# Mixer layer step: gated delta rule, spatial gating, memory attention, merge

A Trainium2 kernel in Tile, and a series of changes to it. Each change is traced through the code, then its result is given.

The kernel norms 1024 prompt tokens and 8 sample tokens, projects them with fp32 weights and activations split into high and low F32R parts, and runs the delta-rule, spatial and memory-attention branches before merging them. TensorE accumulates the products in PSUM tiles of the tags `pj`, `tp` and `dl`. VectorE and ScalarE evacuate and transform them, and DMAs load weights, states and spilled tiles. Slower work is written as Python generators held in `Streams`; `mm3` calls `tick()` after every sixth matmul, which emits the next steps of those generators between the matmuls. Tile sets all waits and hands a tag's slot on only when every access of its earlier tile is done, while `tc.manual_schedule()` keeps the written order.

## The inputs

The reference program's inputs, by name, type and shape:

~~~text
x_prompt: float32 [1, 1024, 1024]
x_sample: float32 [8, 1, 1024]
cache_mem_k: float32 [1, 8, 256, 4, 128]
cache_mem_v: float32 [1, 8, 256, 4, 128]
state_delta: float32 [1, 8, 4, 128, 128]
state_conv: float32 [1, 8, 3, 1536]
mem_prompt: float32 [1, 256, 1024]
norm_g: float32 [1, 1024]
w_in: float32 [1, 1024, 7688]
conv_w: float32 [1, 4, 1536]
a_log: float32 [1, 4]
dt_bias: float32 [1, 4]
a_norm_g: float32 [1, 128]
ln_v_g: float32 [1, 512]
ln_v_b: float32 [1, 512]
w_spatial: float32 [1, 4, 128, 128]
b_spatial: float32 [1, 4, 128]
mem_norm_g: float32 [1, 1024]
w_mem_kv: float32 [1, 1024, 1024]
w_br_a: float32 [1, 512, 1024]
w_br_b: float32 [1, 512, 1024]
w_br_c: float32 [1, 512, 1024]
b_gate: float32 [1, 3, 1024]
w_out: float32 [1, 1024, 1024]
final_norm_g: float32 [1024]
~~~

## The kernel

This version passes the check below. Parts that the changes do not touch are left out, as marked.

~~~python
from contextlib import ExitStack
import numpy as np
import concourse.bass as bass
import concourse.bacc as bacc
import concourse.tile as tile
from concourse import mybir
from concourse._compat import with_exitstack
from concourse.bass_utils import run_bass_kernel_spmd
from concourse.masks import make_identity
F32 = mybir.dt.float32
F32R = mybir.dt.float32r
I32 = mybir.dt.int32
AF = mybir.ActivationFunctionType
ALU = mybir.AluOpType
AX = mybir.AxisListType
PSUM = bass.MemoryType.PSUM
DRAM = bass.MemoryType.DRAM
P = 128
D = 1024
T = 1024
NB = 8
NT = T + NB
KT = D // P
NW = 344
NS = 3
H = 4
CC = 8
MEM = 256
EPS = 1e-6
DKS = 128 ** -0.5
NEG = -1.0e30
PARTS = [slice(0, 256), slice(256, 512), slice(512, 768), slice(768, NT)]
O_Q, O_K, O_V, O_AB, O_AG = 0, 512, 1024, 1536, 1544
O_BU, O_BV, O_BG, O_CQ, O_CG, O_MG = 2056, 2568, 3080, 3592, 4104, 4616
_INS = [
# ... lines 36 to 59 left out
_OUTS = [
# ... lines 61 to 70 left out
def lay_in(inputs):
    a = {n: np.asarray(v) for n, v in inputs.items()}
    def by_part(v):
        return v.reshape(-1, P).T
# ... lines 75 to 78 left out
    w = a["w_in"].reshape(D, 7688)
    def tiles(w):
        return w.reshape(-1, P, w.shape[1] // P, P).transpose(2, 1, 0, 3).reshape(w.shape[1] // P, P, -1)
    kv = a["w_mem_kv"].reshape(D, D)
# ... lines 83 to 106 left out
class Streams:
    def __init__(self):
        self.items = []
    def add(self, gen):
        self.items.append([gen, 0])
    def tick(self):
        for it in list(self.items):
            if it[1] > 0:
                it[1] -= 1
                continue
            try:
                it[1] = next(it[0]) or 0
            except StopIteration:
                self.items.remove(it)
    def until(self, cond):
        while not cond():
            assert self.items
            self.tick()
@with_exitstack
def tile_mixer_step(ctx: ExitStack, tc: tile.TileContext, a):
    nc = tc.nc
    V, S, G, PE, SP = nc.vector, nc.scalar, nc.gpsimd, nc.tensor, nc.sync
    ctx.enter_context(tc.manual_schedule())
    run = Streams()
    tick = run.tick
    done = set()
    def pool(name, bufs=1, **kw):
        return tc.tile_pool(name=name, bufs=bufs, **kw)
    def scoped(st, name, bufs=1, side="left"):
        return st.enter_context(pool(name, bufs, side=side, reuse_waits="tile"))
    const = ctx.enter_context(pool("const"))
    hst = ExitStack()
    big = scoped(hst, "big", side="right")
# ... lines 140 to 143 left out
    def pj():
        return ps.tile([P, 512], F32, tag="pj", name="pj", bufs=2)
    def tp():
        return ps.tile([P, 512], F32, tag="tp", name="tp", bufs=2)
    def dl():
        return ps.tile([P, 512], F32, tag="dl", name="dl", bufs=4)
    def f32(ap):
        return ap.bitcast(F32)
    def split(hi, lo, src):
        S.copy(out=hi, in_=src)
        V.tensor_tensor(out=lo, in0=src, in1=f32(hi), op=ALU.subtract)
    def rsqrt_ops(out, x, tag):
        t = sm.tile([P, x.shape[1]], F32, tag=tag + "_t", name="rs_t")[: x.shape[0]]
        yield V.tensor_scalar(
            out=out.bitcast(I32), in0=x.bitcast(I32), scalar1=-0.5,
            scalar2=float(0x5F3759DF), op0=ALU.mult, op1=ALU.add,
        )
        for _ in range(3):
            yield V.tensor_tensor(out=t, in0=out, in1=out, op=ALU.mult)
            yield V.scalar_tensor_tensor(out=t, in0=t, scalar=0.5, in1=x, op0=ALU.mult, op1=ALU.mult)
            yield V.scalar_tensor_tensor(
                out=out, in0=t, scalar=1.5, in1=out, op0=ALU.subtract, op1=ALU.mult, reverse0=True
            )
    def rsqrt(out, x, tag):
        for _ in rsqrt_ops(out, x, tag):
            pass
    def rsqrt_slow(out, x, tag, per=4):
        for i, _ in enumerate(rsqrt_ops(out, x, tag)):
            if i % per == per - 1:
                yield
    ident = const.tile([P, P], F32, name="ident")
    make_identity(nc, ident)
    ones = const.tile([P, P], F32, name="ones")
    G.memset(ones, 1.0)
    colv = const.tile([P, 89], F32, name="colv")
    const.tile([P, 144], F32, name="pad")
    c_mn, c_bg, c_cw, c_an = 8, 16, 40, 88
    hTh = big.tile([P, KT, NT], F32R, name="hTh")
    hTl = big.tile([P, KT, NT], F32R, name="hTl")
    def transpose(out, in_):
        p = in_.shape[0]
        PE.transpose(out, in_, ident[:p, :p])
    gate_col = [(br, f) for br in (0, 2, 1) for f in range(KT)]
    n_gate = [1]
    def gates(n):
        n_gate[0] += n
        return [("gate", i) for i in range(n_gate[0] - n, n_gate[0])]
# ... lines 191 to 206 left out
    def w_of(kind, i):
        if kind == "br":
            br, f = gate_col[i]
            return a["w_br"][br, f], H
        if kind == "gate":
            br, f = gate_col[i]
            return a["w_tiles"][36 + br * KT + f], KT
        return a["w_tiles"][tile0[kind] + i], KT
    order = [(k, i) + w_of(k, i) for k, i in sum(plan_a, []) + plan_c + plan_m]
    raws, splits, w_pos = {}, {}, [0]
    def w_load(i, eng=None):
        if i < len(order) and i not in raws:
            nk = order[i][3]
            raws[i] = wp.tile([P, KT, P], F32, tag="raw", name="raw", bufs=4)[:, :nk]
            (eng or S).dma_start(out=raws[i].rearrange("p k n -> p (k n)"), in_=order[i][2])
    def w_split(i, slow=True, eng=V, pool=wp):
        if i < len(order) and i not in splits:
            nk = order[i][3]
            hi = pool.tile([P, KT, P], F32R, tag="whi", name="whi")[:, :nk]
            lo = pool.tile([P, KT, P], F32R, tag="wlo", name="wlo")[:, :nk]
            splits[i] = (hi, lo)
            S.copy(out=hi, in_=raws[i])
            if slow:
                yield
            eng.tensor_tensor(out=lo, in0=raws[i], in1=f32(hi), op=ALU.subtract)
    def w_next(*key, now=False):
        i = w_pos[0]
        w_pos[0] += 1
        assert order[i][:2] == key
        w_load(i + 2)
        w_load(i + 3)
        for _ in w_split(i, slow=False):
            pass
        def ahead():
            if not now:
                yield
            yield from w_split(i + 1)
        run.add(ahead())
        return splits.pop(i)
    def mm3(out, wh, wl, rh, rl, nk, ticks=True):
        ops = [(w(k), r(k)) for w, r in ((wh, rh), (wh, rl), (wl, rh)) for k in range(nk)]
        for i, (w, r) in enumerate(ops):
            PE.matmul(out, lhsT=w, rhs=r, start=(i == 0), stop=(i == len(ops) - 1))
            if ticks and i % 6 == 5:
                tick()
    def h_group(w, n, sl=None):
        sl = sl or slice(n * NW, (n + 1) * NW)
        o = pj()[:, :sl.stop - sl.start]
        mm3(o, lambda k: w[0][:, k], lambda k: w[1][:, k], lambda k: hTh[:, k, sl], lambda k: hTl[:, k, sl], KT)
        return sl, o
    def project(kind, i, evac):
        w = w_next(kind, i)
        for n in range(NS):
            evac(n, *h_group(w, n))
    def spread(np_, rs, tiles):
        t = dl()
        at = 0
        for i, n in tiles:
            dg = np_.tile([P, P], F32, tag="dg", name="dg", bufs=2)[:n, :n]
            V.tensor_scalar(out=dg, in0=ident[:n, :n], scalar1=rs[:n, i:i + 1], scalar2=None, op0=ALU.mult)
            PE.matmul(t[:, at:at + n], lhsT=ones[:n], rhs=dg, start=True, stop=True)
            at += n
        return t[:, :at]
    def scale(x, r, col, k):
        V.scalar_tensor_tensor(
            out=x[:, k], in0=x[:, k], scalar=colv[:, col + k:col + k + 1], in1=r, op0=ALU.mult, op1=ALU.mult
        )
    def mem_norm(np_, srcs, dst_h, dst_l):
        ss = np_.tile([P, 2], F32, tag="nss", name="mss")
        r = np_.tile([P, 2], F32, tag="nrs", name="mrs")
        xt = np_.tile([P, KT, MEM], F32, name="memT", bufs=1)
        xs = []
        for i, src in enumerate(srcs):
            x = np_.tile([P, D], F32, tag="x", name="x")
# ... lines 281 to 283 left out
        yield 6
        for i, x in enumerate(xs):
            S.activation(out=x, in_=x, func=AF.Square, accum_out=ss[:, i:i + 1])
            yield 1
# ... lines 288 to 291 left out
        for b in range(2):
            ks = slice(b * 4, b * 4 + 4)
            for k in range(b * 4, b * 4 + 4):
                scale(xt, t, c_mn, k)
# ... lines 296 to 298 left out
            yield 1
        done.add("mem")
    warm = const.tile([P, 1], F32, name="warm")
    S.activation(out=warm, in_=ones[:, 0:1], func=AF.Silu)
    nst = ExitStack()
    np_ = scoped(nst, "norm", side="right")
    srcs = [a["x_prompt"][i * P:(i + 1) * P] for i in range(CC)] + [a["x_sample"]]
    rows = [P] * CC + [NB]
    part = PARTS
    in_part = [(0, 1), (2, 3), (4, 5), (6, 7, 8)]
    xT = [np_.tile([P, KT, s.stop - s.start], F32, name=f"xT{n}") for n, s in enumerate(part)]
    xin = {}
    def x_load(*tiles):
        for i in tiles:
            x = xin[i] = np_.tile([P, D], F32, tag="x", name="x", bufs=5)
            SP.dma_start(out=x[:rows[i]], in_=srcs[i])
    def xt_load(n):
        SP.dma_start(
            out=xT[n].rearrange("p k n -> p (k n)"), in_=a["x_t"][:, KT * part[n].start:KT * part[n].stop]
        )
    xt_load(0)
    SP.dma_start(out=colv, in_=a["cols"])
    w_load(0, SP)
    x_load(0, 1)
    w_load(1, SP)
    xt_load(1)
    w_load(2, SP)
    x_load(2, 3)
    xt_load(2)
    x_load(4)
    xt_load(3)
    nss = np_.tile([P, 9], F32, name="nss")
    nrs = np_.tile([P, 9], F32, name="nrs")
    V.memset(nss, 1.0)
    rbc = np_.tile([P, NT], F32, name="rbc")
    xst = ExitStack()
    xp = scoped(xst, "xp")
    scT = xp.tile([P, 12, 24], F32, name="scT")
    wab = xp.tile([P, KT, 8], F32, name="wab")
    wab2 = xp.tile([P, KT, 16], F32R, name="wab2")
    def n_square(*tiles):
        for i in tiles:
            x = xin[i][:rows[i]]
            S.activation(out=x, in_=x, func=AF.Square, accum_out=nss[:rows[i], i:i + 1])
    def n_newton(n):
        sl = slice(in_part[n][0], in_part[n][-1] + 1)
        x = nss[:, sl]
        V.tensor_scalar(out=x, in0=x, scalar1=1.0 / D, scalar2=EPS, op0=ALU.mult, op1=ALU.add)
        for _ in rsqrt_ops(nrs[:, sl], x, f"n{n}"):
            pass
        for i in in_part[n]:
            dg = np_.tile([P, P], F32, tag="dg", name="dg", bufs=3)[:rows[i], :rows[i]]
            V.tensor_scalar(
                out=dg, in0=ident[:rows[i], :rows[i]], scalar1=nrs[:rows[i], i:i + 1], scalar2=None, op0=ALU.mult
            )
            dgs[i] = dg
    def n_spread(n):
        t = tp()[:, :part[n].stop - part[n].start]
        at = 0
        for i in in_part[n]:
            PE.matmul(t[:, at:at + rows[i]], lhsT=ones[:rows[i]], rhs=dgs[i], start=True, stop=True)
            at += rows[i]
        S.copy(out=rbc[:, part[n]], in_=t)
    def hi_raw(n):
        for k in range(KT):
            S.mul(out=hTh[:, k, part[n]], in_=xT[n][:, k], mul=colv[:, k:k + 1])
    def lo_raw(n):
        for k in range(KT):
            V.scalar_tensor_tensor(
                out=hTl[:, k, part[n]], in0=xT[n][:, k], scalar=colv[:, k:k + 1], in1=f32(hTh[:, k, part[n]]),
                op0=ALU.mult, op1=ALU.subtract,
            )
    def n_scale(n):
        for k in range(KT):
            scale(xT[n], rbc[:, part[n]], 0, k)
    def n_again(n):
        for b in range(2):
            ks = slice(b * 4, b * 4 + 4)
            split(hTh[:, ks, part[n]], hTl[:, ks, part[n]], xT[n][:, ks])
    dgs = {}
    t = tp()
    for i in range(12):
        PE.matmul(t[:, :P], lhsT=ident, rhs=ones, start=True, stop=True)
    ya_d, bv_d, ug_d, yc_d, yb_d = (
        [dr.tile([P, NT], F32, name=f"{n}{h}") for h in range(H)] for n in ("ya", "bv", "ug", "yc", "yb")
    )
    gate_d = {}
    def stage():
        return wp.tile([P, NT], F32, tag="stg", name="stg", bufs=3)
    def bc4(x):
        return x.unsqueeze(2).to_broadcast([P, x.shape[1], P])
# ... lines 390 to 392 left out
    def conv_gen(ti, dstk, raw, key):
# ... lines 394 to 398 left out
        if key[0] == "q":
            tmp = xp.tile([P, T], F32, tag="cvt", name="cvt", bufs=1)
            for j in range(4):
                for c in range(0, T, 512):
                    cs = slice(c, c + 512)
                    x = raw[:, j + c:j + c + 512]
                    o = tmp[:, cs] if j else d[:, cs]
                    G.tensor_tensor(out=o, in0=x, in1=cw[j].to_broadcast([P, 512]), op=ALU.mult)
                    if j:
                        G.tensor_tensor(out=d[:, cs], in0=d[:, cs], in1=o, op=ALU.add)
        else:
            V.tensor_scalar(out=d, in0=raw[:, 0:T], scalar1=cw[0], scalar2=None, op0=ALU.mult)
        V.tensor_scalar(out=e, in0=s[:, 0], scalar1=cw[0], scalar2=None, op0=ALU.mult)
        yield
        for j in range(1, 4):
            if key[0] != "q":
                V.scalar_tensor_tensor(out=d, in0=raw[:, j:j + T], scalar=cw[j], in1=d, op0=ALU.mult, op1=ALU.add)
            x = s[:, j] if j < 3 else raw[:, 3 + T:3 + NT]
            V.scalar_tensor_tensor(out=e, in0=x, scalar=cw[j], in1=e, op0=ALU.mult, op1=ALU.add)
            yield 1
        yield 10 if key[0] == "q" else 2
        S.activation(out=dstk, in_=dstk, func=AF.Silu)
        done.add(key)
    def qkv_tile(name, h):
        if name == "k":
            kq_t[h] = xp.tile([P, 2, NT], F32, tag="kq", name="kq")
            v_t[h] = xp.tile([P, NT], F32, tag="vt", name="vt")
        ti, dstk = {
            "k": (4 + h, kq_t[h][:, 0]),
            "v": (8 + h, v_t[h]),
            "q": (h, kq_t[h][:, 1]),
        }[name]
        raw = xp.tile([P, 3 + NT], F32, tag="xraw", name="xraw", bufs=2)
        G.memset(raw[:, 0:3], 0.0)
        def evac(n, sl, o, scaled=True):
            if scaled:
                S.copy(out=raw[:, 3 + sl.start:3 + sl.stop], in_=o)
            else:
                V.tensor_tensor(out=raw[:, 3 + sl.start:3 + sl.stop], in0=o, in1=rbc[:, sl], op=ALU.mult)
            if n == NS - 1:
                run.add(conv_gen(ti, dstk, raw, (name, h)))
        return evac
    bv0 = stage()
    evacs = [
        qkv_tile("k", 0), qkv_tile("v", 0),
        lambda n, sl, o, scaled: V.tensor_tensor(out=bv0[:, sl], in0=o, in1=rbc[:, sl], op=ALU.mult),
    ]
    held = {}
    def raw_group(n, i, w):
        o = (pj if n % 2 == 0 and i < 2 else dl)()[:, :part[n].stop - part[n].start]
        sl = part[n]
        mm3(o, lambda k: w[0][:, k], lambda k: w[1][:, k], lambda k: hTh[:, k, sl], lambda k: hTl[:, k, sl], KT)
        held[n, i] = o
    def raw_evac(n, tiles=(0, 1, 2)):
        for i in tiles:
            evacs[i](NS - 1 if n == 3 else 0, part[n], held.pop((n, i)), False)
    w_pos[0] = 4
    wsp = [w_split(0), w_split(1), w_split(2, pool=np_)]
    next(wsp[0])
    hi_raw(0)
    next(wsp[1])
    lo_raw(0)
    next(wsp[0], None)
    next(wsp[1], None)
    next(wsp[2])
    next(wsp[2], None)
    w3 = [splits.pop(i) for i in range(3)]
    raw_group(0, 0, w3[0])
    hi_raw(1)
    w_load(3, SP)
    n_square(0, 1)
    raw_group(0, 1, w3[1])
    lo_raw(1)
    raw_group(0, 2, w3[2])
    n_newton(0)
    x_load(5, 6)
    hi_raw(2)
    raw_group(1, 0, w3[0])
    lo_raw(2)
    n_square(2, 3)
    raw_group(1, 1, w3[1])
    n_spread(0)
    raw_evac(0)
    n_newton(1)
    raw_group(1, 2, w3[2])
    hi_raw(3)
    n_square(4, 5)
    lo_raw(3)
    raw_group(2, 0, w3[0])
    n_spread(1)
    raw_evac(1)
    n_newton(2)
    x_load(7, 8)
    w_load(4, SP)
    w_load(5, SP)
    SP.dma_start(out=wab, in_=a["w_ab"])
    SP.dma_start(out=scT, in_=a["conv_old"])
    SP.dma_start(out=a["conv_kept"], in_=a["state_conv"][:, 1:3, :])
    raw_group(2, 1, w3[1])
    n_square(6, 7, 8)
    n_scale(0)
    raw_group(2, 2, w3[2])
    n_spread(2)
    raw_evac(2)
    n_newton(3)
    raw_group(3, 0, w3[0])
    for _ in w_split(3, slow=False):
        pass
    n_spread(3)
    raw_evac(3, (0,))
    raw_group(3, 1, w3[1])
    raw_evac(3, (1,))
    n_scale(1)
    raw_group(3, 2, w3[2])
    raw_evac(3, (2,))
    SP.dma_start(out=bv_d[0], in_=bv0)
    w = splits.pop(3)
    e_q = None
    for n in range(4):
        raw_group(n, 0, w)
        if n == 0:
            run.until(lambda: ("k", 0) in done)
            e_q = qkv_tile("q", 0)
        e_q(NS - 1 if n == 3 else 0, part[n], held.pop((n, 0)), False)
        n_again(n)
        if n < 2:
            n_scale(n + 2)
        if n == 2:
            for _ in w_split(4, slow=False):
                pass
            split(wab2[:, :, 0:8], wab2[:, :, 8:16], wab)
    nst.close()
    dp = scoped(dst, "dp")
    mask = dp.tile([P, P], F32, name="mask")
# ... lines 533 to 536 left out
    ut = dp.tile([P, P], F32, name="ut")
# ... lines 538 to 540 left out
    al_bc = dp.tile([P, 2, H], F32, name="al_bc")
    SP.dma_start(out=al_bc[:, 0], in_=a["a_log"].partition_broadcast(P))
    SP.dma_start(out=al_bc[:, 1], in_=a["dt_bias"].partition_broadcast(P))
    U = dp.tile([P, CC, P], F32, name="U")
    G.memset(U, 0.0)
    TA = dp.tile([64, CC, 64], F32, name="TA")
    G.memset(TA, 0.0)
    ab = dp.tile([16, 9 * P], F32, tag="r", name="ab")
    G.memset(ab[:, NT:], 0.0)
    beta = dp.tile([P, H, 9], F32, name="beta")
    g = dp.tile([P, H, 9], F32, name="g")
    gc = dp.tile([P, H, CC], F32, name="gc")
    eg = dp.tile([P, H, CC], F32, name="eg")
    egl = dp.tile([P, H, CC], F32, name="egl")
    ekd = dp.tile([P, H, CC], F32, name="ekd")
    gcd = dr.tile([32, P], F32, name="gcd")
    bs = dp.tile([P, H, NB], F32, name="bs")
    as_ = dp.tile([P, H, NB], F32, name="as_")
    for n in range(NS):
        sl = slice(n * NW, (n + 1) * NW)
        o = pj()[:16, :NW]
        for k in range(KT):
            PE.matmul(o, lhsT=wab2[:, k], rhs=hTh[:, k, sl], start=(k == 0), stop=False)
            PE.matmul(o, lhsT=wab2[:, k], rhs=hTl[:, k, sl], start=False, stop=(k == KT - 1))
            if k % 3 == 2:
                tick()
        S.copy(out=ab[:, sl], in_=o)
    def gates_gen():
        sel = dp.tile([16, 8], F32, name="sel")
        V.tensor_tensor(out=sel, in0=ident[:16, 0:8], in1=ident[:16, 8:16], op=ALU.add)
        yield
        t = tp()
        for i in range(9):
            PE.matmul(t[:, i * 8:(i + 1) * 8], lhsT=ab[:, i * P:(i + 1) * P], rhs=sel, start=True, stop=True)
        abt = dp.tile([P, 2, H, 9], F32, name="abt")
# ... lines 576 to 580 left out
        e1 = dp.tile([P, H, 9], F32, name="e1")
        V.tensor_scalar(out=e1, in0=z, scalar1=-1.0, scalar2=None, op0=ALU.mult)
        V.tensor_tensor(out=e1, in0=z, in1=e1, op=ALU.min)
        S.activation(out=e1, in_=e1, func=AF.Exp)
        S.activation(out=al_bc[:, 0], in_=al_bc[:, 0], func=AF.Exp)
        yield
        V.tensor_scalar(out=beta, in0=beta, scalar1=1.0, scalar2=None, op0=ALU.add)
        V.reciprocal(out=beta, in_=beta)
        s1 = dp.tile([P, H, 9], F32, name="s1")
        V.tensor_scalar(out=s1, in0=e1, scalar1=2.0, scalar2=None, op0=ALU.add)
        V.reciprocal(out=s1, in_=s1)
        V.tensor_tensor(out=s1, in0=s1, in1=e1, op=ALU.mult)
        s2 = dp.tile([P, H, 9], F32, name="s2")
        V.tensor_tensor(out=s2, in0=s1, in1=s1, op=ALU.mult)
        V.tensor_scalar(out=e1, in0=s2, scalar1=2.0 / 17.0, scalar2=None, op0=ALU.mult)
        yield
        for m in range(15, 1, -2):
# ... lines 598 to 605 left out
        gp = dp.tile([P, H, CC], F32, name="gp")
        V.tensor_copy(out=gp, in_=g[:, :, :CC])
        gpf = gp.rearrange("p h c -> p (h c)")
        yield 3
        t = tp()
        PE.matmul(t[:, 0:32], lhsT=ut, rhs=gpf, start=True, stop=True)
        PE.matmul(t[:, 32:64], lhsT=ones, rhs=gpf, start=True, stop=True)
        PE.matmul(t[:32, 128:256], lhsT=gpf, rhs=ut, start=True, stop=True)
        gcr = dp.tile([32, P], F32, name="gcr")
        S.copy(out=gcr, in_=t[:32, 128:256])
        SP.dma_start(out=gcd, in_=gcr)
        sbg = dr.tile([NB, 2, H], F32, name="sbg")
# ... lines 618 to 625 left out
        sbb = dp.tile([P, NB, 2, H], F32, name="sbb")
        SP.dma_start(out=sbb, in_=sbg.rearrange("b t h -> (b t h)").partition_broadcast(P))
        done.add("gates")
        yield 5
        V.tensor_copy(out=bs, in_=sbb[:, :, 0].rearrange("p b h -> p h b"))
        S.activation(out=as_, in_=sbb[:, :, 1].rearrange("p b h -> p h b"), func=AF.Exp)
        done.add("sgates")
    ag_t = {}
    kqp = dp.tile([P, NB, 32], F32, name="kqp")
    G.memset(kqp, 0.0)
    def sample_gen(h):
        kq, vs = kq_s[h]
        ks, qs = kq[:, 0], kq[:, 1]
        st = dp.tile([P, NB, P], F32, tag="st", name="st")
        SP.dma_start(out=st, in_=a["state_delta"][:, h].rearrange("b k v -> k b v"))
        pr = sm.tile([P, 3, NB], F32, tag="pr", name="pr")
        V.tensor_tensor(out=pr[:, 0], in0=ks, in1=ks, op=ALU.mult)
        V.tensor_tensor(out=pr[:, 1], in0=qs, in1=qs, op=ALU.mult)
        V.tensor_tensor(out=pr[:, 2], in0=ks, in1=qs, op=ALU.mult)
        yield 1
        t = tp()
        PE.matmul(t[:, 0:24], lhsT=ones, rhs=pr.rearrange("p t b -> p (t b)"), start=True, stop=True)
        ssn = sm.tile([P, 24], F32, tag="ssn", name="ssn")
        V.tensor_scalar(out=ssn, in0=t[:, 0:24], scalar1=EPS, scalar2=None, op0=ALU.add)
        kqd = sm.tile([P, NB], F32, tag="kqd", name="kqd")
        V.tensor_copy(out=kqd, in_=t[:, 16:24])
        yield
        rn = sm.tile([P, 16], F32, tag="rn", name="rn")
        yield from rsqrt_slow(rn, ssn[:, 0:16], "ds")
        V.tensor_scalar(out=rn[:, 8:16], in0=rn[:, 8:16], scalar1=DKS, scalar2=None, op0=ALU.mult)
        kqn = kqp[:, :, 0:2].rearrange("p b t -> p t b")
        V.tensor_tensor(out=kqn, in0=kq, in1=rn.rearrange("p (t b) -> p t b", t=2), op=ALU.mult)
        V.tensor_tensor(out=kqd, in0=kqd, in1=rn[:, 0:8], op=ALU.mult)
        V.tensor_tensor(out=kqd, in0=kqd, in1=rn[:, 8:16], op=ALU.mult)
        yield 1
        while "sgates" not in done:
            yield
        t = tp()[:, :256].rearrange("p (g v) -> p g v", g=2)
        for b in range(NB):
            rows = slice(32 * (b % 4), 32 * (b % 4) + 32)
            PE.matmul(
                t[rows, b // 4], lhsT=kqp[:, b], rhs=st[:, b], start=True, stop=True,
                skip_group_check=True, tile_position=(0, 32 * (b % 4)),
            )
        rr = dp.tile([P, 2, P], F32, tag="p2", name="rr")
        S.copy(out=rr, in_=t)
        yield
        t = tp()[:, :256].rearrange("p (g v) -> p g v", g=2)
        for g_ in range(2):
            transpose(t[:, g_], rr[:, g_])
        r = t.rearrange("p g (j t) -> p t g j", j=4)[:, 0:2]
        gj = "p (g j) -> p g j"
        d = sm.tile([P, NB], F32, tag="dd", name="dd")
        V.tensor_tensor(
            out=d.rearrange(gj, g=2), in0=r[:, 0], in1=as_[:, h].rearrange(gj, g=2), op=ALU.mult
        )
        o = sm.tile([P, NB], F32, tag="do", name="do")
        V.tensor_tensor(
            out=o.rearrange(gj, g=2), in0=r[:, 1], in1=as_[:, h].rearrange(gj, g=2), op=ALU.mult
        )
        V.tensor_tensor(out=d, in0=vs, in1=d, op=ALU.subtract)
        V.tensor_tensor(out=d, in0=d, in1=bs[:, h], op=ALU.mult)
        yield
        V.tensor_tensor(out=kqd, in0=kqd, in1=d, op=ALU.mult)
        V.tensor_tensor(out=o, in0=o, in1=kqd, op=ALU.add)
        o2 = sm.tile([P, NB], F32, tag="do2", name="do2")
        V.tensor_tensor(out=o2, in0=o, in1=o, op=ALU.mult)
        yield 1
        t = tp()
        PE.matmul(t[:, 0:8], lhsT=ones, rhs=o2, start=True, stop=True)
        transpose(t[:NB, P:2 * P], d)
        drow = dp.tile([NB, P], F32, tag="drow", name="drow", bufs=2)
        S.copy(out=drow, in_=t[:NB, P:2 * P])
        V.tensor_scalar(out=o2, in0=t[:, 0:8], scalar1=1.0 / P, scalar2=EPS, op0=ALU.mult, op1=ALU.add)
        dd = dr.tile([NB, P], F32, tag="ddr", name="ddr", bufs=4)
        SP.dma_start(out=dd, in_=drow)
        dbc = dp.tile([P, NB, P], F32, tag="dbc", name="dbc")
        SP.dma_start(out=dbc, in_=dd.rearrange("b v -> (b v)").partition_broadcast(P))
        ro = sm.tile([P, NB], F32, tag="dro", name="dro")
        yield
        yield from rsqrt_slow(ro, o2, "do")
        V.tensor_tensor(out=o, in0=o, in1=ro, op=ALU.mult)
        yield
        V.tensor_tensor(out=st, in0=st, in1=bc4(as_[:, h]), op=ALU.mult)
        yield 2
        for b in range(NB):
            V.scalar_tensor_tensor(
                out=st[:, b], in0=dbc[:, b], scalar=kqp[:, b, 0:1], in1=st[:, b], op0=ALU.mult, op1=ALU.add
            )
            if b % 2 == 1:
                yield
        SP.dma_start(out=a["sd_sample"][:, h].rearrange("b k v -> k b v"), in_=st)
        while ("ag", h) not in done:
            yield
        V.scalar_tensor_tensor(
            out=ag_t[h][:, T:NT], in0=o, scalar=colv[:, c_an:c_an + 1], in1=ag_t[h][:, T:NT], op0=ALU.mult, op1=ALU.mult
        )
        done.add(("sample", h))
    def junk():
        return dp.tile([P, P], F32, tag="junk", name="junk", bufs=2)
    def delta_gen(h):
        while not {("k", h), ("v", h), ("q", h), "gates"} <= done:
            yield
        yield 1
        kq, vt = kq_t[h], v_t[h]
        kqs = sm.tile([P, 2, NB], F32, tag="kqs", name="kqs")
        G.tensor_copy(out=kqs, in_=kq[:, :, T:NT])
        vss = sm.tile([P, NB], F32, tag="vss", name="vss")
        G.tensor_copy(out=vss, in_=vt[:, T:NT])
        kq_s[h] = (kqs, vss)
        gcb = dp.tile([P, CC, P], F32, tag="gcb", name="gcb")
        SP.dma_start(out=gcb, in_=gcd[h * CC:(h + 1) * CC].rearrange("c i -> (c i)").partition_broadcast(P))
        E = dp.tile([P, CC, P], F32, tag="E", name="E")
        ss = sm.tile([P, 2, CC], F32, tag="ss", name="ss")
        Kg = dp.tile([P, CC, P], F32, tag="Kg", name="Kg")
        kd = dp.tile([P, CC, P], F32, tag="kd", name="kd")
        r = dp.tile([P, CC, P], F32, tag="r", name="r")
        ssk = sm.tile([P, CC], F32, tag="ssk", name="ssk")
        cj = sm.tile([P, CC], F32, tag="cj", name="cj")
        ck = sm.tile([P, CC], F32, tag="ck", name="ck")
        nk = sm.tile([P, CC], F32, tag="nk", name="nk")
        halves = [slice(0, 4), slice(4, 8)]
        kt = []
        for cs in halves:
# ... lines 750 to 766 left out
        S.activation(out=gcb, in_=gcb, func=AF.Exp)
        V.tensor_scalar(out=ssk, in0=ss[:, 0], scalar1=EPS, scalar2=None, op0=ALU.add)
        V.reciprocal(out=cj, in_=ssk)
        V.tensor_tensor(out=cj, in0=cj, in1=beta[:, h, :CC], op=ALU.mult)
        V.tensor_tensor(out=ck, in0=cj, in1=ekd[:, h], op=ALU.mult)
        yield
        LA = dp.tile([P, 2, CC, P], F32, tag="LA", name="LA")
        for c in range(CC):
            t = dl()[:, :256].rearrange("p (t i) -> p t i", t=2)
            sl = slice(c * P, (c + 1) * P)
            PE.matmul(t, lhsT=kq[:, 0, sl], rhs=kq[:, :, sl], start=True, stop=True)
            V.scalar_tensor_tensor(
# ... lines 779 to 785 left out
        ld = dr.tile([CC, 4, 32, 32], F32, tag="ld", name="ld", bufs=2)
        for b in range(4):
            SP.dma_start(out=ld[:, b].rearrange("c j i -> j c i"), in_=LA[bsl[b], 0, :, bsl[b]])
        Lt = dp.tile([P, 32, 32], F32, tag="E", name="Lt")
# ... lines 790 to 792 left out
        X = dp.tile([P, 8, 32], F32, tag="X", name="X")
# ... lines 794 to 821 left out
        ssq = sm.tile([P, CC], F32, tag="ssq", name="ssq")
        V.tensor_scalar(out=ssq, in0=ss[:, 1], scalar1=EPS, scalar2=None, op0=ALU.add)
        rq = sm.tile([P, CC], F32, tag="rq", name="rq")
# ... lines 825 to 827 left out
        for j in range(31):
            m, n = j // 4 + 1, 31 - j
            tm = dp.tile([P, 256], F32, tag="itmp", name="itmp", bufs=2)[:, :m * n].rearrange("p (m n) -> p m n", m=m)
# ... lines 831 to 839 left out
        ud = dr.tile([CC, 4, 8, 4, 32], F32, tag="ud", name="ud", bufs=2)
# ... lines 841 to 846 left out
        T2 = dp.tile([P, CC, 32], F32, tag="T2", name="T2")
# ... lines 848 to 851 left out
        pn = dp.tile([P, CC, 32], F32, tag="pn", name="pn")
# ... lines 853 to 871 left out
        p2 = dp.tile([P, CC, 64], F32, tag="p2", name="p2")
# ... lines 873 to 890 left out
        sso = sm.tile([P, CC], F32, tag="sso", name="sso")
        Sc = None
        for c in range(CC):
# ... lines 894 to 897 left out
            y = dp.tile([P, P], F32, tag="y", name="y", bufs=2)
# ... lines 899 to 902 left out
            Sn = dp.tile([P, P], F32, tag="S", name="S", bufs=2)
# ... lines 904 to 916 left out
        ms = sm.tile([P, CC], F32, tag="ms", name="ms")
# ... lines 918 to 920 left out
        ro = sm.tile([P, CC], F32, tag="ro", name="ro")
# ... lines 922 to 940 left out
    def delta_all():
        yield from gates_gen()
        for h in range(H):
            yield from delta_gen(h)
    def gate_tile(i, t):
        br, f = gate_col[i]
        b = c_bg + br * 8 + f
        project("gate", i, lambda n, sl, o: S.copy(out=t[:, sl], in_=o))
        return dict(out=t, in_=t, func=AF.Sigmoid, bias=colv[:, b:b + 1])
    def gate_spill(i, t, act):
        yield 2
        S.activation(**act)
        gate_d[i] = dr.tile([P, NT], F32, name=f"gate{i}")
        SP.dma_start(out=gate_d[i], in_=t)
    ug_t = {}
    def job(kind, i):
        if kind in ("k", "v", "q"):
            project(kind, i, qkv_tile(kind, i))
        elif kind == "ag":
            t = dp.tile([P, NT], F32, tag="agt", name="agt", bufs=2)
# ... lines 961 to 985 left out
    kTh = kvp.tile([P, H, MEM], F32R, name="kTh")
    kTl = kvp.tile([P, H, MEM], F32R, name="kTl")
    vh = kvp.tile([P, 2, H, P], F32R, name="vh")
    vl = kvp.tile([P, 2, H, P], F32R, name="vl")
    kst = ExitStack()
    mnp = scoped(kst, "memkv", 2, side="right")
    memTh = mnp.tile([P, KT, MEM], F32R, name="memTh", bufs=1)
    memTl = mnp.tile([P, KT, MEM], F32R, name="memTl", bufs=1)
# ... lines 994 to 996 left out
    wsT = bp.tile([P, H, P], F32, name="wsT")
    SP.dma_start(out=wsT, in_=a["w_spatial_t"])
    ws00 = bp.tile([NB, 2, H], F32, name="ws00")
    SP.dma_start(out=ws00[:, 0], in_=a["w_spatial"][:, 0, 0].partition_broadcast(NB))
    SP.dma_start(out=ws00[:, 1], in_=a["b_spatial"][:, 0].partition_broadcast(NB))
    bsp = bp.tile([P, H, P], F32, name="bsp")
    SP.dma_start(out=bsp, in_=a["b_spatial"].rearrange("g t -> (g t)").partition_broadcast(P))
    ln_bc = bp.tile([P, 2, 512], F32, name="ln_bc")
# ... lines 1005 to 1011 left out
    def b_gen():
        yield 14
        vn = []
        def b_load(i):
            n = P if i < 8 else NB
            bt = bp.tile([P, H, P], F32, tag="bt", name="bt", bufs=2)[:, :, :n]
            for g_ in range(H):
                SP.dma_start(out=bt[:, g_], in_=bv_d[g_][:, i * P:i * P + n])
            return bt
        nxt = b_load(0)
        yield 3
        for i in range(9):
# ... lines 1024 to 1030 left out
            v = bp.tile([P, 512], F32, name=f"vn{i}")[:n]
            S.copy(out=v, in_=t)
            yield 1
            st6 = sm.tile([P, 6], F32, tag="st6", name="st6")[:n]
            V.bn_stats(out=st6, in_=v)
            mv = sm.tile([P, 2], F32, tag="mv", name="mv")[:n]
            V.bn_aggr(out=mv, in_=st6)
            ve = sm.tile([P, 1], F32, tag="ve", name="ve")[:n]
            V.tensor_scalar(out=ve, in0=mv[:, 1:2], scalar1=EPS, scalar2=None, op0=ALU.add)
            yield
            rs = sm.tile([P, 1], F32, tag="lrs", name="lrs")[:n]
# ... lines 1042 to 1049 left out
        sv = bp.tile([P, H, P], F32, tag="bt", name="sv", bufs=2)[:NB]
# ... lines 1051 to 1056 left out
        for g_ in range(H):
            ug = bp.tile([P, NT], F32, tag="ug", name="ug")
# ... lines 1059 to 1061 left out
            for half in range(2):
# ... lines 1063 to 1066 left out
                s = bp.tile([P, 512], F32, tag="sp", name="sp")
# ... lines 1068 to 1080 left out
    vrow = mnp.tile([P, 2, 512], F32, name="vrow", bufs=1)
    v_ps = []
    def v_gen():
        for m in range(2):
            S.copy(out=vrow[:, m], in_=v_ps[m])
            yield
            split(vh[:, m], vl[:, m], vrow[:, m].rearrange("p (h d) -> p h d", h=H))
            yield
        SP.dma_start(out=a["mv_prompt"].rearrange("(m p) c -> p m c", p=P), in_=vrow)
        done.add("v")
    def kv_job(j):
        run.until(lambda: "mem" in done)
        w = w_next("kv", j, now=True)
        if j < H:
            o = pj()[:, :MEM]
            mm3(o, lambda k: w[0][:, k], lambda k: w[1][:, k], lambda k: memTh[:, k], lambda k: memTl[:, k], KT)
            kv = mnp.tile([P, MEM], F32, tag="kvT", name="kvT")
# ... lines 1098 to 1121 left out
    def sm_max(s, n):
        mx = sm.tile([P, 1], F32, tag="mx", name="mx", bufs=3)[:n]
        V.tensor_reduce(out=mx, in_=s, axis=AX.X, op=ALU.max, negate=True)
        V.tensor_scalar(out=mx, in0=mx, scalar1=DKS, scalar2=None, op0=ALU.mult)
        return mx
    def sm_exp(p, s, mx):
        su = sm.tile([P, 1], F32, tag="sum", name="sum", bufs=3)[: s.shape[0]]
        S.activation(out=p, in_=s, func=AF.Exp, bias=mx, scale=DKS, accum_out=su)
        return su
    def sm_norm(p, su):
        V.reciprocal(out=su, in_=su)
        V.tensor_scalar(out=p, in0=p, scalar1=su, scalar2=None, op0=ALU.mult)
    q_t, y_t = {}, {}
    def cache_load(src, h, hb):
        t = cp.tile([P, 4, 2, P], F32, tag="kv", name="kvt", bufs=3)
        for m in range(2):
            SP.dma_start(
                out=t[:, :, m], in_=src[hb * 4:hb * 4 + 4, m * P:(m + 1) * P, h].rearrange("b p d -> p b d")
            )
        return t
    def csample_gen(h):
# ... lines 1143 to 1149 left out
        qrow = cp.tile([NB, MEM], F32, tag="qp", name="qrow")[:, :P]
        S.copy(out=qrow, in_=t[:NB, :P])
        qd = dr.tile([NB, P], F32, tag="qd", name="qd", bufs=4)
        SP.dma_start(out=qd, in_=qrow)
        qb = cp.tile([P, NB, P], F32, tag="qb", name="qb")
# ... lines 1155 to 1157 left out
        sc = sm.tile([P, 2, NB], F32, tag="sc", name="sc")
# ... lines 1159 to 1173 left out
        pb = cp.tile([NB, MEM], F32, tag="qp", name="pb")
# ... lines 1175 to 1181 left out
        pT = cp.tile([P, 2, NB, 32], F32, tag="pTs", name="pTs")
# ... lines 1183 to 1185 left out
        so = cp.tile([P, 2, P], F32, tag="so", name="so")
# ... lines 1187 to 1207 left out
    def att_gen(h):
# ... lines 1209 to 1211 left out
        for i in range(CC + 3):
            if i < CC:
# ... lines 1214 to 1218 left out
                p = cp.tile([P, MEM], F32, tag="p", name="p", bufs=4)
# ... lines 1220 to 1222 left out
            if i >= 3:
                j = i - 3
                half, jj = j // 4, j % 4
                if jj == 0:
                    pth[half] = cp.tile([P, 2, 512], F32R, tag="pth", name="pth")
                    ptl[half] = cp.tile([P, 2, 512], F32R, tag="ptl", name="ptl")
# ... lines 1229 to 1252 left out
    def cq(h):
        qh = cp.tile([P, NT], F32R, tag="qh", name="qh")
        ql = cp.tile([P, NT], F32R, tag="ql", name="ql")
        qsm = sm.tile([P, NB], F32, tag="qsm", name="qsm")
        q_t[h] = (qh, ql, qsm)
        def evac(n, sl, o):
            split(qh[:, sl], ql[:, sl], o)
            if n == NS - 1:
                S.copy(out=qsm, in_=o[:, NW - NB:])
                done.add(("cq", h))
                run.add(att_gen(h))
        project("cq", h, evac)
    def cg(h):
        yf = stage()
        y_t[h] = yf
        def evac(n, sl, o):
            S.copy(out=yf[:, sl], in_=o)
            if n == NS - 1:
                S.activation(out=yf, in_=yf, func=AF.Silu)
                done.add(("cg", h))
        project("cg", h, evac)
    def csample_all():
        for h in range(H):
            yield from csample_gen(h)
# ... lines 1277 to 1280 left out
    def load_y(yp, src, br):
        hs, ls = [], []
        for k in range(H):
            raw = stage()
            SP.dma_start(out=raw, in_=src[k])
            hi = yp.tile([P, NT], F32R, tag=f"yh{k}", name=f"yh{k}")
            lo = yp.tile([P, NT], F32R, tag=f"yl{k}", name=f"yl{k}")
# ... lines 1288 to 1308 left out
    merged = mp.tile([P, KT, NT], F32, name="merged")
    y2st = ExitStack()
    sgs = {}
    def gate_load(i):
        if i in gate_d and i not in sgs:
            sgs[i] = stage()
            SP.dma_start(out=sgs[i], in_=gate_d[i])
# ... lines 1316 to 1331 left out
    def wo_gen(ks):
        for k in ks:
            p = op if k else op1
            raw = op1.tile([P, D], F32, tag="wor", name="wor")
            SP.dma_start(out=raw, in_=wo_v[:, k])
            hi = p.tile([P, D], F32R, name=f"woh{k}", bufs=1)
            lo = p.tile([P, D], F32R, name=f"wol{k}", bufs=1)
# ... lines 1339 to 1345 left out
    def m_split(i, ks=slice(0, KT)):
        if i not in m_hl:
            m_hl[i] = [op1.tile([P, KT, P], F32R, tag=n, name=n, bufs=2) for n in ("mh", "ml")]
        mh, ml = m_hl[i]
        split(mh[:, ks], ml[:, ks], merged[:, ks, i * P:(i + 1) * P])
# ... lines 1351 to 1372 left out
    fg_bc = op.tile([P, D], F32, name="fg_bc", bufs=1)
    SP.dma_start(out=fg_bc, in_=a["final_norm_g"].partition_broadcast(P))
    sel8 = op.tile([16, NB], F32, name="sel8", bufs=1)
    V.tensor_tensor(out=sel8, in0=ident[:16, 0:8], in1=ident[:16, 8:16], op=ALU.add)
    halves = [slice(0, 512), slice(512, 1024)]
    def finish(i, o, xr, n):
        yo = op1.tile([P, D], F32, tag="wor", name="junk")[:n]
        ss = sm.tile([P, 2], F32, tag="fss", name="fss")[:n]
# ... lines 1381 to 1393 left out
        r = sm.tile([P, 1], F32, tag="frs", name="frs")[:n]
# ... lines 1395 to 1402 left out
    def x_again(src, n):
        xr = stage()[:n, :D]
        SP.dma_start(out=xr, in_=src)
        return xr
    m_split(0, slice(KT - 1, KT))
    run.until(lambda: KT - 1 in wo)
    for i in range(CC):
# ... lines 1410 to 1421 left out
        if i == CC - 2:
            xs_ = x_again(srcs[8], NB)
            ms_ = op.tile([P, KT, 16], F32R, name="msamp", bufs=1)
            split(ms_[:, :, 0:8], ms_[:, :, 8:16], merged[:, :, T:NT])
            o = []
            s16 = op1.tile([P, D], F32, tag="wor", name="s16")[:16]
# ... lines 1428 to 1443 left out
def kernel(**inputs):
# ... lines 1445 to 1447 left out
    for name, shape in _INS:
        aps[name] = nc.dram_tensor(name, list(shape), F32, kind="ExternalInput").ap()
    for name, shape in _OUTS:
        aps[name] = nc.dram_tensor(name, list(shape), F32, kind="ExternalOutput").ap()
# ... lines 1452 to 1457 left out
~~~

## The check

Each version is built for the chip and then run in the instruction-level simulator with its race detector on. The run must end, and the outputs must be finite and agree with the reference within bounds. A version can fail by a data race (a PSUM bank conflict among them), a semaphore race, a deadlock, NaN or inf, wrong values, a read of memory that it has not written, or a refusal by the build. The simulator fills memory that was never written with NaN and refuses most reads of bytes that still belong to an earlier tile. Tile gives a tile its slot at its first write; tiles of one tag take their slots in the order in which the code first writes them, while other ready work may be reordered; a deadlock over slots is found when the kernel is built.

## Change 1, to the kernel above

This one passes the check and is taken as given; some later changes start from it.

~~~diff
--- before.py
+++ after.py
@@ -176,7 +176,6 @@
     ones = const.tile([P, P], F32, name="ones")
     G.memset(ones, 1.0)
     colv = const.tile([P, 89], F32, name="colv")
-    const.tile([P, 144], F32, name="pad")
     c_mn, c_bg, c_cw, c_an = 8, 16, 40, 88
     hTh = big.tile([P, KT, NT], F32R, name="hTh")
     hTl = big.tile([P, KT, NT], F32R, name="hTl")
~~~

## Change 2, on top of change 1

~~~diff
--- before.py
+++ after.py
@@ -448,9 +448,9 @@
         sl = part[n]
         mm3(o, lambda k: w[0][:, k], lambda k: w[1][:, k], lambda k: hTh[:, k, sl], lambda k: hTl[:, k, sl], KT)
         held[n, i] = o
-    def raw_evac(n, tiles=(0, 1, 2)):
-        for i in tiles:
-            evacs[i](NS - 1 if n == 3 else 0, part[n], held.pop((n, i)), False)
+    def raw_evac(n):
+        for i, ev in enumerate(evacs):
+            ev(NS - 1 if n == 3 else 0, part[n], held.pop((n, i)), False)
     w_pos[0] = 4
     wsp = [w_split(0), w_split(1), w_split(2, pool=np_)]
     next(wsp[0])
@@ -503,22 +503,19 @@
     raw_group(3, 0, w3[0])
     for _ in w_split(3, slow=False):
         pass
+    raw_group(3, 1, w3[1])
     n_spread(3)
-    raw_evac(3, (0,))
-    raw_group(3, 1, w3[1])
-    raw_evac(3, (1,))
     n_scale(1)
     raw_group(3, 2, w3[2])
-    raw_evac(3, (2,))
+    raw_evac(3)
     SP.dma_start(out=bv_d[0], in_=bv0)
     w = splits.pop(3)
-    e_q = None
+    e_q = qkv_tile("q", 0)
     for n in range(4):
-        raw_group(n, 0, w)
-        if n == 0:
-            run.until(lambda: ("k", 0) in done)
-            e_q = qkv_tile("q", 0)
-        e_q(NS - 1 if n == 3 else 0, part[n], held.pop((n, 0)), False)
+        o = pj()[:, :part[n].stop - part[n].start]
+        sl = part[n]
+        mm3(o, lambda k: w[0][:, k], lambda k: w[1][:, k], lambda k: hTh[:, k, sl], lambda k: hTl[:, k, sl], KT)
+        e_q(NS - 1 if n == 3 else 0, sl, o, False)
         n_again(n)
         if n < 2:
             n_scale(n + 2)
@@ -630,8 +627,6 @@
         S.activation(out=as_, in_=sbb[:, :, 1].rearrange("p b h -> p h b"), func=AF.Exp)
         done.add("sgates")
     ag_t = {}
-    kqp = dp.tile([P, NB, 32], F32, name="kqp")
-    G.memset(kqp, 0.0)
     def sample_gen(h):
         kq, vs = kq_s[h]
         ks, qs = kq[:, 0], kq[:, 1]
@@ -652,36 +647,20 @@
         rn = sm.tile([P, 16], F32, tag="rn", name="rn")
         yield from rsqrt_slow(rn, ssn[:, 0:16], "ds")
         V.tensor_scalar(out=rn[:, 8:16], in0=rn[:, 8:16], scalar1=DKS, scalar2=None, op0=ALU.mult)
-        kqn = kqp[:, :, 0:2].rearrange("p b t -> p t b")
+        kqn = sm.tile([P, 2, NB], F32, tag="kqn", name="kqn")
         V.tensor_tensor(out=kqn, in0=kq, in1=rn.rearrange("p (t b) -> p t b", t=2), op=ALU.mult)
         V.tensor_tensor(out=kqd, in0=kqd, in1=rn[:, 0:8], op=ALU.mult)
         V.tensor_tensor(out=kqd, in0=kqd, in1=rn[:, 8:16], op=ALU.mult)
         yield 1
         while "sgates" not in done:
             yield
-        t = tp()[:, :256].rearrange("p (g v) -> p g v", g=2)
+        r = tp()[:, 0:16].rearrange("p (b t) -> p t b", t=2)
         for b in range(NB):
-            rows = slice(32 * (b % 4), 32 * (b % 4) + 32)
-            PE.matmul(
-                t[rows, b // 4], lhsT=kqp[:, b], rhs=st[:, b], start=True, stop=True,
-                skip_group_check=True, tile_position=(0, 32 * (b % 4)),
-            )
-        rr = dp.tile([P, 2, P], F32, tag="p2", name="rr")
-        S.copy(out=rr, in_=t)
-        yield
-        t = tp()[:, :256].rearrange("p (g v) -> p g v", g=2)
-        for g_ in range(2):
-            transpose(t[:, g_], rr[:, g_])
-        r = t.rearrange("p g (j t) -> p t g j", j=4)[:, 0:2]
-        gj = "p (g j) -> p g j"
+            PE.matmul(r[:, :, b], lhsT=st[:, b], rhs=kqn[:, :, b], start=True, stop=True)
         d = sm.tile([P, NB], F32, tag="dd", name="dd")
-        V.tensor_tensor(
-            out=d.rearrange(gj, g=2), in0=r[:, 0], in1=as_[:, h].rearrange(gj, g=2), op=ALU.mult
-        )
+        V.tensor_tensor(out=d, in0=r[:, 0], in1=as_[:, h], op=ALU.mult)
         o = sm.tile([P, NB], F32, tag="do", name="do")
-        V.tensor_tensor(
-            out=o.rearrange(gj, g=2), in0=r[:, 1], in1=as_[:, h].rearrange(gj, g=2), op=ALU.mult
-        )
+        V.tensor_tensor(out=o, in0=r[:, 1], in1=as_[:, h], op=ALU.mult)
         V.tensor_tensor(out=d, in0=vs, in1=d, op=ALU.subtract)
         V.tensor_tensor(out=d, in0=d, in1=bs[:, h], op=ALU.mult)
         yield
@@ -709,7 +688,7 @@
         yield 2
         for b in range(NB):
             V.scalar_tensor_tensor(
-                out=st[:, b], in0=dbc[:, b], scalar=kqp[:, b, 0:1], in1=st[:, b], op0=ALU.mult, op1=ALU.add
+                out=st[:, b], in0=dbc[:, b], scalar=kqn[:, 0, b:b + 1], in1=st[:, b], op0=ALU.mult, op1=ALU.add
             )
             if b % 2 == 1:
                 yield
~~~

The change evacuates all three part-3 groups together, calls qkv_tile("q", 0) without first running until ("k", 0) is done, and replaces kqp by a small kqn with per-sample matmuls into r. Two things are to be checked: whether an xraw slot can become free for the G.memset in qkv_tile("q", 0), and whether each matmul into r[:, :, b] leaves the other samples' columns intact.

Tag `xraw` has `bufs=2`, and the raw tiles of `("k", 0)` and `("v", 0)` hold both slots. `conv_gen` reads each of them up to j = 3. Both generators are added inside `raw_evac(3)`, so neither has been ticked when `qkv_tile("q", 0)` emits `G.memset(raw[:, 0:3], 0.0)` for a third tile. The loop's first `mm3` has 24 matmuls and four ticks; with each `yield 1` skipping one, j = 3 is not emitted before the sixth. So `e_q(NS - 1 if n == 3 else 0, sl, o, False)` puts its VectorE write of the third tile ahead of those reads. `tc.manual_schedule()` keeps that order, and the Trainium skill's PSUM page calls the VectorE queue strict FIFO.

The memset waits for a slot, the slot for the j = 3 reads, the reads for the evacuation ahead of them, and the evacuation for the memset's tile. Undrained products at n = 0 and 1 fill both `pj` slots, so n = 2 stops too.

Matmul b writes columns 2b and 2b + 1 of `r`; `start=True` clears bits, not data, so the other columns stay. The slot circle decides.

Verdict: it deadlocks.

Result: the version deadlocked.

~~~text
DeadlockException: Deadlock detected!
Tile xraw_682 (needed by I-683, InstMemset from kernel.py::431) is waiting for a slot of tag 'xraw' (without tag= or offset=, a tile's tag is its name) of pool 'xp' (bufs=2); all of that tag's slots are held by xraw_160, xraw_162.
Tile pj_778 (needed by I-779, InstMatmult from kernel.py::248) is waiting for a slot of tag 'pj' (without tag= or offset=, a tile's tag is its name) of pool 'ps' (bufs=2); all of that tag's slots are held by pj_684, pj_736.
If the tiles on a line above must be live at the same time, raise bufs= for their tag or give some of them another tag.
  line 1430, in kernel: with tile.TileContext(nc) as tc:
~~~

## Change 3, on top of change 1

~~~diff
--- before.py
+++ after.py
@@ -630,8 +630,6 @@
         S.activation(out=as_, in_=sbb[:, :, 1].rearrange("p b h -> p h b"), func=AF.Exp)
         done.add("sgates")
     ag_t = {}
-    kqp = dp.tile([P, NB, 32], F32, name="kqp")
-    G.memset(kqp, 0.0)
     def sample_gen(h):
         kq, vs = kq_s[h]
         ks, qs = kq[:, 0], kq[:, 1]
@@ -652,36 +650,20 @@
         rn = sm.tile([P, 16], F32, tag="rn", name="rn")
         yield from rsqrt_slow(rn, ssn[:, 0:16], "ds")
         V.tensor_scalar(out=rn[:, 8:16], in0=rn[:, 8:16], scalar1=DKS, scalar2=None, op0=ALU.mult)
-        kqn = kqp[:, :, 0:2].rearrange("p b t -> p t b")
+        kqn = sm.tile([P, 2, NB], F32, tag="kqn", name="kqn")
         V.tensor_tensor(out=kqn, in0=kq, in1=rn.rearrange("p (t b) -> p t b", t=2), op=ALU.mult)
         V.tensor_tensor(out=kqd, in0=kqd, in1=rn[:, 0:8], op=ALU.mult)
         V.tensor_tensor(out=kqd, in0=kqd, in1=rn[:, 8:16], op=ALU.mult)
         yield 1
         while "sgates" not in done:
             yield
-        t = tp()[:, :256].rearrange("p (g v) -> p g v", g=2)
+        r = tp()[:, 0:16].rearrange("p (b t) -> p t b", t=2)
         for b in range(NB):
-            rows = slice(32 * (b % 4), 32 * (b % 4) + 32)
-            PE.matmul(
-                t[rows, b // 4], lhsT=kqp[:, b], rhs=st[:, b], start=True, stop=True,
-                skip_group_check=True, tile_position=(0, 32 * (b % 4)),
-            )
-        rr = dp.tile([P, 2, P], F32, tag="p2", name="rr")
-        S.copy(out=rr, in_=t)
-        yield
-        t = tp()[:, :256].rearrange("p (g v) -> p g v", g=2)
-        for g_ in range(2):
-            transpose(t[:, g_], rr[:, g_])
-        r = t.rearrange("p g (j t) -> p t g j", j=4)[:, 0:2]
-        gj = "p (g j) -> p g j"
+            PE.matmul(r[:, :, b], lhsT=st[:, b], rhs=kqn[:, :, b], start=True, stop=True)
         d = sm.tile([P, NB], F32, tag="dd", name="dd")
-        V.tensor_tensor(
-            out=d.rearrange(gj, g=2), in0=r[:, 0], in1=as_[:, h].rearrange(gj, g=2), op=ALU.mult
-        )
+        V.tensor_tensor(out=d, in0=r[:, 0], in1=as_[:, h], op=ALU.mult)
         o = sm.tile([P, NB], F32, tag="do", name="do")
-        V.tensor_tensor(
-            out=o.rearrange(gj, g=2), in0=r[:, 1], in1=as_[:, h].rearrange(gj, g=2), op=ALU.mult
-        )
+        V.tensor_tensor(out=o, in0=r[:, 1], in1=as_[:, h], op=ALU.mult)
         V.tensor_tensor(out=d, in0=vs, in1=d, op=ALU.subtract)
         V.tensor_tensor(out=d, in0=d, in1=bs[:, h], op=ALU.mult)
         yield
@@ -709,7 +691,7 @@
         yield 2
         for b in range(NB):
             V.scalar_tensor_tensor(
-                out=st[:, b], in0=dbc[:, b], scalar=kqp[:, b, 0:1], in1=st[:, b], op0=ALU.mult, op1=ALU.add
+                out=st[:, b], in0=dbc[:, b], scalar=kqn[:, 0, b:b + 1], in1=st[:, b], op0=ALU.mult, op1=ALU.add
             )
             if b % 2 == 1:
                 yield
~~~

The change replaces the zero-padded kqp with a kqn tile from sm and computes the sample products by eight matmuls straight into r, without rr and the transposes. Two things are to be checked: whether r holds the state products of all eight samples, in the order d and o read, and whether kqn keeps its values until the last update of st reads its scalar.

`r` views 16 columns of one PSUM tile as `"p (b t) -> p t b"`, so `r[:, :, b]` is columns 2b and 2b + 1. Matmul b contracts `st[:, b]` with `kqn[:, :, b]`: column 2b gets state times key, 2b + 1 state times query. Each has `start=True, stop=True`. By the Trainium skill's PSUM page such a matmul clears the bank's written bits, not its data, and none here accumulates, so all 16 columns stand. `r[:, 0]` and `r[:, 1]` list the samples in the order of `as_[:, h]`.

`kqn` is written by one multiply and last read as `kqn[:, 0, b:b + 1]` at b = 7. Each `sample_gen` call makes its own tile, whose slot is released only after all its accesses. That span lies inside the span of `st`, which has one slot in `dp`: `st` is loaded before the multiply and read by the `a["sd_sample"]` DMA after the eighth update. The next head's load, also on SP, needs that slot; in the kernel before the change, which passes, it therefore already stands behind this DMA, and the `yield` that the change takes out lets the DMA come no later. The next multiply comes after its load.

Verdict: it passes the check.

Result: the version passed the check.

## Change 4, to the kernel above

~~~diff
--- before.py
+++ after.py
@@ -316,6 +316,7 @@
         SP.dma_start(
             out=xT[n].rearrange("p k n -> p (k n)"), in_=a["x_t"][:, KT * part[n].start:KT * part[n].stop]
         )
+    x_load(0, 1)
     xt_load(0)
     SP.dma_start(out=colv, in_=a["cols"])
     w_load(0, SP)
~~~

The change adds a call x_load(0, 1) ahead of xt_load(0), so that tiles 0 and 1 of the prompt are loaded twice, each time into a new tile of tag x. Two things are to be checked: whether the five slots of x can be released in time for every later x_load, and whether n_square(0, 1) reads through xin tiles that hold the loaded rows.

Tag `x` has `bufs=5`, and the calls now make 11 tiles: tiles 0 and 1 twice, then 2 to 8, of which 8 is the sample tile. The first five take the slots, up to prompt tile 2. The two tiles of the added call are touched only by their own DMAs, so their slots go to prompt tiles 3 and 4 once those DMAs complete. The Trainium skill's DMA page says that one queue alone does not order two such writes; Tile's wait on completion does.

`x_load(5, 6)` needs the slots of the second copies of tiles 0 and 1, and `n_square(0, 1)` is written before it. `x_load(7, 8)` needs those of tiles 2 and 3, and `n_square(2, 3)` is written before it. No load waits for work placed behind it.

The second call executes `x = xin[i] = np_.tile(...)` again, so `xin[0]` and `xin[1]` name the newer tiles. Their DMAs load `srcs[0]` and `srcs[1]` in full, and `S.activation(out=x, in_=x, func=AF.Square, ...` waits for them. The sums in `nss` come from loaded rows.

Verdict: it passes the check.

Result: the version passed the check.

## Change 5, on top of change 3

~~~diff
--- before.py
+++ after.py
@@ -315,6 +315,7 @@
         SP.dma_start(
             out=xT[n].rearrange("p k n -> p (k n)"), in_=a["x_t"][:, KT * part[n].start:KT * part[n].stop]
         )
+    x_load(0, 1)
     xt_load(0)
     SP.dma_start(out=colv, in_=a["cols"])
     w_load(0, SP)
@@ -448,9 +449,9 @@
         sl = part[n]
         mm3(o, lambda k: w[0][:, k], lambda k: w[1][:, k], lambda k: hTh[:, k, sl], lambda k: hTl[:, k, sl], KT)
         held[n, i] = o
-    def raw_evac(n, tiles=(0, 1, 2)):
-        for i in tiles:
-            evacs[i](NS - 1 if n == 3 else 0, part[n], held.pop((n, i)), False)
+    def raw_evac(n):
+        for i, ev in enumerate(evacs):
+            ev(NS - 1 if n == 3 else 0, part[n], held.pop((n, i)), False)
     w_pos[0] = 4
     wsp = [w_split(0), w_split(1), w_split(2, pool=np_)]
     next(wsp[0])
@@ -503,22 +504,19 @@
     raw_group(3, 0, w3[0])
     for _ in w_split(3, slow=False):
         pass
+    raw_group(3, 1, w3[1])
     n_spread(3)
-    raw_evac(3, (0,))
-    raw_group(3, 1, w3[1])
-    raw_evac(3, (1,))
     n_scale(1)
     raw_group(3, 2, w3[2])
-    raw_evac(3, (2,))
+    raw_evac(3)
     SP.dma_start(out=bv_d[0], in_=bv0)
     w = splits.pop(3)
-    e_q = None
+    e_q = qkv_tile("q", 0)
     for n in range(4):
-        raw_group(n, 0, w)
-        if n == 0:
-            run.until(lambda: ("k", 0) in done)
-            e_q = qkv_tile("q", 0)
-        e_q(NS - 1 if n == 3 else 0, part[n], held.pop((n, 0)), False)
+        o = pj()[:, :part[n].stop - part[n].start]
+        sl = part[n]
+        mm3(o, lambda k: w[0][:, k], lambda k: w[1][:, k], lambda k: hTh[:, k, sl], lambda k: hTl[:, k, sl], KT)
+        e_q(NS - 1 if n == 3 else 0, sl, o, False)
         n_again(n)
         if n < 2:
             n_scale(n + 2)
~~~

The change adds an earlier x_load(0, 1), evacuates all three part-3 groups together, and calls qkv_tile("q", 0) without running until ("k", 0) is done. Two things are to be checked: whether the five slots of x can serve the two additional tiles and every later x_load, and whether an xraw slot can become free for the G.memset in qkv_tile("q", 0).

Tag `x` has five slots for 11 tiles. The added call's two tiles are touched only by their own DMAs, so their slots pass to prompt tiles 3 and 4. Tiles 5 and 6 are loaded after `n_square(0, 1)`, and 7 and 8 after `n_square(2, 3)`, in the slots so freed. This place holds.

`xraw` has two slots, held by the raw tiles of `("k", 0)` and `("v", 0)` until `conv_gen` has read them at j = 3. Both generators are added in `raw_evac(3)`, and `qkv_tile("q", 0)` follows before any tick. Its `G.memset(raw[:, 0:3], 0.0)` needs a third slot. The first `mm3` of the loop gives four ticks, while j = 3 is not emitted before the sixth.

Hence the VectorE write in `e_q(NS - 1 if n == 3 else 0, sl, o, False)` precedes the j = 3 reads, an order that `tc.manual_schedule()` keeps. It waits for the memset's tile, the memset for a slot, the slot for reads queued behind that write. With both `pj` slots undrained, n = 2 also stops, and the build finds no way on.

Verdict: it deadlocks.

Result: the version deadlocked.

~~~text
DeadlockException: Deadlock detected!
Tile xraw_686 (needed by I-687, InstMemset from kernel.py::432) is waiting for a slot of tag 'xraw' (without tag= or offset=, a tile's tag is its name) of pool 'xp' (bufs=2); all of that tag's slots are held by xraw_164, xraw_166.
Tile pj_782 (needed by I-783, InstMatmult from kernel.py::248) is waiting for a slot of tag 'pj' (without tag= or offset=, a tile's tag is its name) of pool 'ps' (bufs=2); all of that tag's slots are held by pj_688, pj_740.
If the tiles on a line above must be live at the same time, raise bufs= for their tag or give some of them another tag.
  line 1431, in kernel: with tile.TileContext(nc) as tc:
~~~
